# A change to a kernel

A Trainium2 kernel in raw Bass. Each change is traced through the code before it is run; then its result is given, and at the end why.

## The inputs

From the reference program:

~~~python
D_MODEL = 1024
BATCH = 1
SEQ = 512
DEPTH = 1
HEAD_DIM = 64
RWKV_HEADS = 16
RWKV_DIM = RWKV_HEADS * HEAD_DIM
DECAY_LORA = 64
AAA_LORA = 64
GATE_LORA = 160
GN_EPS = HEAD_DIM * 1e-5
RWKV_IN = 3 * RWKV_DIM + DECAY_LORA + AAA_LORA + GATE_LORA
DIL_GROUPS = ((128, 1), (512, 4), (2048, 16))
HEADS_PER_GROUP = 4
ATTN_HEADS = 3 * HEADS_PER_GROUP
ATTN_DIM = ATTN_HEADS * HEAD_DIM
ATTN_OUT_DIM = HEADS_PER_GROUP * HEAD_DIM
IN_SPLITS = (RWKV_DIM, RWKV_DIM, RWKV_DIM, DECAY_LORA, AAA_LORA, GATE_LORA,
             ATTN_DIM, ATTN_DIM, ATTN_DIM, D_MODEL, D_MODEL)
N_IN = RWKV_IN + 3 * ATTN_DIM + 2 * D_MODEL
MEM_LEN = 256
XATTN_HEADS = 4
XATTN_HEAD_DIM = D_MODEL // XATTN_HEADS
FFN_DIM = 4 * D_MODEL
NORM_EPS = 1e-6
DEPTH_2 = 2
F_WIDTH = D_MODEL
F_GROUP_DIM = 128
F_GROUPS = F_WIDTH // F_GROUP_DIM
RET_HEADS = 4
RET_DK = D_MODEL // RET_HEADS
RET_DV = D_MODEL // RET_HEADS
RET_QK = RET_HEADS * RET_DK
RET_V = RET_HEADS * RET_DV
CHUNK = 128
N_MOD = 6
def setup_inputs(seed=0):
    out = dict(first_inputs(seed))
    for name, value in second_inputs(seed + 1).items():
        if name != "x":
            out[name + "_2"] = value
    return out
def setup_inputs(seed=0):
    import zlib
    import numpy as np
    out = dict(_drawn_inputs(seed))
    spreads = {}
    factors = {'norm_mix_g': 3.945,
     'w2': 3.452,
     'a0': 4.133,
     'k_k': 5.35,
     'k_a': 3.173,
     'gn_w': 8.0,
     'gn_b': 8.0,
     'norm_x_g': 8.0,
     'norm_mem_g': 8.0,
     'norm_ffn_g': 3.089,
     'norm1_g_2': 7.319,
     'norm2_g_2': 6.045,
     'conv_b_2': 6.457,
     'final_g_2': 2.843}
    for name, (base, spread) in spreads.items():
        noise = np.random.default_rng([zlib.crc32(name.encode()), seed]).standard_normal(out[name].shape)
        drawn = base * np.exp(spread * noise) if base else spread * noise
        out[name] = __import__('jax').numpy.asarray(drawn.astype(out[name].dtype))
    for name, factor in factors.items():
        out[name] = (out[name] * factor).astype(out[name].dtype)
    return out
~~~

## The kernel

This version passes the check below. Parts that the changes do not touch are left out, as marked.

~~~python
import itertools
from contextlib import ExitStack
import numpy as np
import concourse.bass as bass
from concourse import mybir
P = 128
F32 = mybir.dt.float32
F32R = mybir.dt.float32r
ALU = mybir.AluOpType
ACT = mybir.ActivationFunctionType
AX_X = mybir.AxisListType.X
D = 1024
# ... lines 13 to 16 left out
CH = 64
NC = S // CH
# ... lines 19 to 38 left out
    at, out = 0, {}
# ... lines 40 to 49 left out
TABLE = [("ident", 128), ("ones", 128), ("heads", 128), ("centre", 128), ("strict", 64), ("incl", 64), ("level", 6 * 64),
# ... lines 51 to 62 left out
        self.tiles, self.stages, self.source, self.conv, self.splits, self.gates = [], {}, [], [], {}, {}
# ... lines 64 to 67 left out
    def plain(self, name, weight, layer, col, n, row=0, k=KT, src="A1"):
        start, per = len(self.tiles), UNIT // P
# ... lines 70 to 89 left out
        at = {}
# ... lines 91 to 100 left out
        def add(at, key, weight, col, src, order=range(KT)):
# ... lines 102 to 134 left out
            self.tiles[t]["bank"] = BANKS - 1
    def place(self):
        on, uses, nxt = {}, [0] * BANKS, 0
# ... lines 138 to 168 left out
        p.tiles[t]["bank"] = j % (BANKS - 1)
# ... lines 170 to 182 left out
        p.tiles[t]["bank"] = 3 * j
    for j, t in enumerate(range(*p.stages["x_q"])):
        p.tiles[t]["bank"] = (2, 1, 0, 3)[j % 4]
    p.split("n_ffn", "A1", 8, "x_q")
    before = "x_out"
# ... lines 188 to 191 left out
        before = f"down{c}"
# ... lines 193 to 206 left out
        before = f"ret_out{l}"
# ... lines 208 to 214 left out
def build_program(nc, plan, ap, out):
    tiles, stages, conv, splits = plan.tiles, plan.stages, plan.conv, plan.splits
# ... lines 217 to 230 left out
    with ctx:
# ... lines 232 to 234 left out
        def sem(name):
            if name not in sems:
                sems[name] = ctx.enter_context(nc.semaphore(name))
            return sems[name]
# ... lines 239 to 260 left out
        psum = ctx.enter_context(nc.psum_tensor("bank", [P, 8, 512], F32))
# ... lines 262 to 279 left out
        ident, ones, heads, centring, strict, incl, ident_c, reset, quads = (
            tab(n) for n in ("ident", "ones", "heads", "centre", "strict", "incl", "ident_c", "reset", "quads"))
# ... lines 282 to 295 left out
        AR0 = take(NC, 2, CH)
        GATES_AT = free_at[0]
        HC = NC // 2
        free_at[0] += 4 * S
        TRI, LAB, LAK = (take(HC, 2, CH) for _ in range(3))
        PX, TRIT = (take(NC, CH) for _ in range(2))
        AZ = take(NC, 2, CH)
        KT_, VT_, MRK = (take(HC, 2, CH) for _ in range(3))
        RBB = take(HC, 2 * 2, CH)
        TAZ = take(HC, 2, P)
# ... lines 306 to 312 left out
        AR1 = take(NC, 2, CH)
        MCX = take(NC, CH)
        take(NC * CH)
        BK, KK_, NP_, SC_ = (take(NC, CH) for _ in range(4))
        free_at[0] = 5 * KT * S // 4 + 3 * S
        YT, YSQ, BO1 = (take(S) for _ in range(3))
        arena = main_arena
        ARs, BOs = (AR0, AR1), (BO0, BO1)
# ... lines 321 to 356 left out
        def waves(n, rows=P):
# ... lines 358 to 425 left out
            return tiles[t]["bank"]
        def evacuated(eng, t):
            eng.wait_ge(sem(f"bank_free{bank_of(t)}"), tiles[t]["use"])
        def all_evacuated(eng, stage):
            for t in tiles[stages[stage][1] - 1]["on"].values():
# ... lines 431 to 483 left out
        STEPS = [("aB", "v"), ("bM", "v"), ("X0", "a"), ("P1", "v"), ("kM", "v"), ("D1", "v"), ("tV", "a"),
# ... lines 485 to 487 left out
                 ("scan", "v"), ("Y", "a")]
# ... lines 489 to 495 left out
        def emptied(eng, name, p):
            e, n = EMPTIED[name, p]
            eng.wait_ge(sem("rw_emptied_" + e), n)
        def made(eng, name, p):
            early = 1 if name == "aB" and p else 0
            late = 1 if name == "Y" and p + 1 < PAIRS else 0
# ... lines 502 to 504 left out
        def in_columns(name, p, w):
            return slot_of(name, p)[:, :, 0:4 * w].rearrange("p b (d s) -> p b d s", s=w)
        def by_token(x):
            return x.rearrange("p d h s -> p h d s")
        def by_head(x):
            return x.rearrange("p (d r) s -> p r d s", r=2)
        HALVES = slice(0, CH), slice(CH, P)
        def state(c):
            return SC_[:, c, :] if c > 1 else NP_[:, 0, :]
# ... lines 514 to 635 left out
        def _(pool):
            done = [0]
            def low_weights(end):
                for u in range(done[0], min(end, n_units)):
# ... lines 640 to 649 left out
                    for c in range(0, UNIT, UNIT // 4):
# ... lines 651 to 653 left out
                        ins = nc.gpsimd.tensor_tensor(w_lo[:, k, cols], weights_of(u)[:, cols], w_hi[:, k, cols].bitcast(F32),
# ... lines 655 to 658 left out
                done[0] = max(done[0], min(end, n_units))
# ... lines 660 to 677 left out
        def _(pe):
# ... lines 679 to 773 left out
            def sum_last(name, n=S):
# ... lines 775 to 778 left out
                for c in range(n // P):
                    cols = slice(c * P, (c + 1) * P)
                    nc.tensor.matmul(banks[5][:, c:c + 1], square_sum[:, cols], ones[:, 0:1], start=(c == 0), stop=False,
                                     skip_group_check=True)
                pe.wait_ge(sem("sq_ready"), s + 1)
                for c in range(n // P):
                    cols = slice(c * P, (c + 1) * P)
                    mm = nc.tensor.matmul(banks[5][:, c:c + 1], squares[:, s % 2, cols], ones[:, 0:1], start=False,
                                          stop=True, skip_group_check=True)
                mm.then_inc(sem("sq_used"), 1)
            def sum_half(name, h):
# ... lines 790 to 793 left out
                for c in chunks:
                    nc.tensor.matmul(o[:, c:c + 1], square_sum[:, c * P:(c + 1) * P], ones[:, 0:1],
                                     start=(c == chunks[0]), stop=False, skip_group_check=True)
                pe.wait_ge(sem("sq_ready"), s + 1)
                for c in chunks:
                    mm = nc.tensor.matmul(o[:, c:c + 1], squares[:, s % 2, c * P:(c + 1) * P], ones[:, 0:1],
                                          start=False, stop=True, skip_group_check=True)
                mm.then_inc(sem("sq_used"), 1)
            def sum_first_half(name):
                pe.wait_ge(sem("sq_used"), half_square(name, KT - 1, 0) + 1)
                pe.wait_ge(sem("stats_ready"), requests[0])
                for c in range(TC // 2):
                    mm = nc.tensor.matmul(half_bank(0)[:, c:c + 1], square_sum[:, c * P:(c + 1) * P], ones[:, 0:1],
                                          start=(c == 0), stop=True, skip_group_check=True)
                if name == "final":
                    pe.wait_ge(sem("scaled_sq_used"), FULL + TAIL)
                    for c in range(TC // 2):
                        mm = nc.tensor.matmul(half_bank(0)[:, TC + c:TC + c + 1], scaled_square_sum[:, c * P:(c + 1) * P],
                                              ones[:, 0:1], start=(c == 0), stop=True, skip_group_check=True)
                mm.then_inc(sem("first_half_summed"), 1)
            def sum_second_half(norm):
                sum_half(norm, 1)
                if norm == "final":
# ... lines 817 to 819 left out
                    for c in chunks:
                        nc.tensor.matmul(half_bank(1)[:, TC + c:TC + c + 1], scaled_square_sum[:, c * P:(c + 1) * P],
                                         ones[:, 0:1], start=(c == chunks[0]), stop=False, skip_group_check=True)
                    pe.wait_ge(sem("scaled_sq_ready"), s + 1)
                    for c in chunks:
                        mm = nc.tensor.matmul(half_bank(1)[:, TC + c:TC + c + 1], scaled_squares[:, s % 2, c * P:(c + 1) * P],
                                              ones[:, 0:1], start=False, stop=True, skip_group_check=True)
# ... lines 827 to 857 left out
            def opening_unscaled(name, split):
                t0 = stages[name][0]
                for k in range(KT):
                    for t in range(t0, t0 + 3):
                        tile(t, splits[split][0], only=k)
                    if k == 4:
                        pe.wait_ge(sem("sq_used"), squares_before("ffn") + KT)
                        pe.wait_ge(sem("stats_ready"), requests[0])
                        for c in range(TC):
                            mm = nc.tensor.matmul(banks[5][:, c:c + 1], square_sum[:, c * P:(c + 1) * P], ones[:, 0:1],
                                                  start=(c == 0), stop=True, skip_group_check=True)
# ... lines 869 to 871 left out
            def spread_residual():
                r = requests[0] - 2
                for c in range(TC):
                    mm = nc.tensor.transpose(banks[7][:, c * P:(c + 1) * P],
                                             rsqrt(r + c // 2)[:, c % 2:c % 2 + 1].to_broadcast([P, P]), ident)
                mm.then_inc(sem("residual_spread"), 1)
            def spread(bank, n=S, first=0):
# ... lines 879 to 881 left out
                for c in range(n // P):
                    mm = nc.tensor.transpose(bank[:, c * P:(c + 1) * P],
                                             rsqrt(r)[:, first + c:first + c + 1].to_broadcast([P, P]), ident)
# ... lines 885 to 901 left out
            def gated_stage(name, one, other, done=0):
                for t in range(stages[name][0] + done, stages[name][1]):
# ... lines 904 to 957 left out
            def turn(it):
                pe.wait_ge(sem("att_p"), it + 1)
                pe.wait_ge(sem("att_scored"), min(it + 2, 2 * TC))
                for b, at, w in turned_banks(it):
                    for n in range(at, at + w, P):
                        e, k = divmod(n, att_width(it))
                        mm = nc.tensor.transpose(banks[b][:, n - at:n - at + P], SCS[it % 2][:, e, k:k + P], ident)
                mm.then_inc(sem("att_t"), 1)
            def weigh(it):
                m, c = it // TC, it % TC
                pe.wait_ge(sem("att_turned"), it + 1)
                if c == 0:
                    all_evacuated(pe, f"v{m}")
                if it == TC:
                    pe.wait_ge(sem("tmp_ready"), splits["y_attn"][0] + 1)
                bl = att_blocks(it)
                for n, (g, kc) in enumerate(bl):
                    for e in range(2):
                        at, k = 384 * m + P * g + 64 * e, e * att_width(it) + n * P
                        mm = nc.tensor.matmul(banks[7][64 * e:64 * (e + 1), c * P:(c + 1) * P], VT[:, kc, at:at + 64],
                                              PT[:, k:k + P], start=(n == 0), stop=(n == len(bl) - 1))
                mm.then_inc(sem("att_y"), 1)
            def next_blocks(i, blocks):
                for k in blocks:
                    tile(stages["rkv1"][0] + i, splits["n_mix"][0], only=k)
            slot(0, 0)
            for it in range(2 * TC + 1):
                if it < 2 * TC:
                    scores(it)
                    if it:
                        slot(it, 0)
                else:
                    next_blocks(0, range(0, 2))
                if it:
                    turn(it - 1)
                if it < 2 * TC:
                    slot(it, 1)
                else:
                    next_blocks(0, range(2, 6))
                if it:
                    weigh(it - 1)
                if it < 2 * TC:
                    slot(it, 2)
            pe.wait_ge(sem("ld_masks"), 16)
            def start_group(name, p):
                n = STEP_NO[name, p] - 2
                if n >= 0:
                    emptied(pe, *STEP_AT[n])
                return slot_of(name, p)
            def to_tokens(name, p, lhs, rhs, w=CH):
                o = start_group(name, p)
                for d in range(NC // 2):
                    for h in range(2):
                        for r in range(2):
                            mm = nc.tensor.matmul(o[HALVES[r], h, w * d:w * (d + 1)], lhs(HALVES[h], 2 * d + r),
                                                  rhs(HALVES[h], 2 * d + r), start=True, stop=True)
                mm.then_inc(sem("rw_made"), 1)
            def to_heads(name, p, *terms, w=CH):
                o = start_group(name, p)
                for d in range(NC // 2):
                    for i, (lhs, rhs) in enumerate(terms):
                        for r in range(2):
                            for h in range(2):
                                mm = nc.tensor.matmul(o[HALVES[h], r, w * d:w * (d + 1)], lhs(HALVES[r], d, h),
                                                      rhs(HALVES[r], d, h), start=(i == 0), stop=(i == len(terms) - 1))
                mm.then_inc(sem("rw_made"), 1)
            def turned(name, p, src):
                o = start_group(name, p)
                for d in range(NC // 2):
                    mm = nc.tensor.transpose(o[:, 0, P * d:P * (d + 1)], src[:, P * d:P * (d + 1)], ident)
                mm.then_inc(sem("rw_made"), 1)
            def turned_a(p):
                o = start_group("tA", p)
                for c in range(NC):
                    for rows in HALVES:
                        mm = nc.tensor.matmul(o[rows, 0, CH * c:CH * (c + 1)], ARs[p % 2][rows, c, 0, :], ident_c[rows],
                                              start=True, stop=True)
                mm.then_inc(sem("rw_made"), 1)
            def next_rates(p):
                o = start_group("zz", p)
                pe.wait_ge(sem("lw_landed"), 16 * (p + 2))
                for h, rows in enumerate(HALVES):
# ... lines 1040 to 1062 stand in the diff
            def flat_tokens(x):
                return x.rearrange("p d h s -> p (d h s)")
            def key_sums(b, p):
                pe.wait_ge(sem("rw_kk_sq"), p + 1)
                for c in range(TC):
                    for r, rows in enumerate(HALVES):
                        mm = nc.tensor.matmul(b[rows, 2 * c:2 * c + 2], RK[:, P * c + CH * r:P * c + CH * (r + 1)],
                                              heads[:, 0:P:CH], start=True, stop=True)
                return mm
            def side(name, p):
                if (name, p) not in SIDE_AT:
                    return
                b = banks[7]
                side_free(pe, name, p)
                if name == "zw":
                    pe.wait_ge(sem("lw_landed"), 16 * (p + 1))
                    mm = nc.tensor.matmul(b[:], LW_DA[0:64, :], LORA[0:64, :], start=True, stop=True)
                elif name == "za":
                    mm = nc.tensor.matmul(b[:], LW_DA[64:128, :], LORA[64:128, :], start=True, stop=True)
                elif name == "zg":
                    pe.wait_ge(sem("gate_weights_low"), p + 1)
                    nc.tensor.matmul(b[:], LW_G_HI[:, 0, :], GD_HI[:, 0, :], start=True, stop=False)
                    nc.tensor.matmul(b[:], LW_G_HI[:, 0, :], GD_LO, start=False, stop=False)
                    nc.tensor.matmul(b[:], LW_G_LO, GD_HI[:, 0, :], start=False, stop=False)
                    mm = nc.tensor.matmul(b[:], LW_G_HI[:, 1, :], GD_HI[:, 1, :], start=False, stop=True)
                elif name == "ks":
                    mm = key_sums(b, p)
                elif name == "kb":
                    requests[0] += 1
                    pe.wait_ge(sem("key_scales"), p + 1)
                    for d in range(NC // 2):
                        mm = nc.tensor.transpose(b[:, P * d:P * (d + 1)],
                                                 KEY_SCALES[:, 2 * d:2 * d + 2, :].rearrange("p r s -> p (r s)"), ident)
                    mm.then_inc(sem("spread"), 1)
                    return
                elif name == "bo":
                    pe.wait_ge(sem("rk_low"), p + 1)
                    nc.tensor.matmul(b[:], HEADS_R, RKH, start=True, stop=False)
                    mm = nc.tensor.matmul(b[:], HEADS_R, RKL, start=False, stop=True)
                else:
# ... lines 1103 to 1109 stand in the diff
            next_blocks(0, range(6, KT))
            pe.wait_ge(sem("lora_ready"), 1)
            pe.wait_ge(sem("tmp_ready"), splits["y_attn"][0] + 2)
            side("zw", 0)
            next_blocks(1, range(0, 2))
            side("za", 0)
            next_blocks(1, range(2, 5))
            side("kb", 0)
            next_blocks(1, range(5, KT))
            next_blocks(2, range(KT))
            filler = [t for p in range(PAIRS) for t in beside(p)]
            piece = [0]
            def pieces_until(end, inside=None):
                while piece[0] < min(end, KT * len(filler)):
                    tile(filler[piece[0] // KT], n_mix, only=piece[0] % KT, inside=inside)
                    piece[0] += 1
            def removals(p):
                pe.wait_ge(sem("rw_a"), p + 1)
                pe.wait_ge(sem("rw_b"), p + 1)
                to_tokens("aB", p, lambda rows, c: ARs[p % 2][rows, c, 0, :], lambda rows, c: BK[rows, c, :])
            for p in range(PAIRS):
                due = KT * sum(len(beside(q)) for q in range(p + 1))
                def pieces(n):
                    pieces_until(min(piece[0] + n, due + KT // 2))
                AR = ARs[p % 2]
                more = p + 1 < PAIRS
                def ahead_side(name):
                    if more:
                        side(name, p + 1)
                    else:
                        pieces(1)
                def of(x, a=None, b=None):
                    return lambda rows, d, h: x[rows, d, h, a:b]
                def left(rows, c):
                    return TRIT[rows, c, :]
                def solved(l):
                    turned(f"X{l}", p, flat_tokens(TRI))
                def below(l):
                    to_heads(f"P{l}", p, (of(LAB), of(TRI)))
                def raised(l):
                    emptied(pe, f"P{l}", p)
                    emptied(pe, f"X{l - 1}", p)
                    to_tokens(f"D{l}", p, left, lambda rows, c: PX[rows, c, :])
                def scan_step(b, c):
                    if c == 1:
                        emptied(pe, "N", p)
                    else:
                        pe.wait_ge(sem("rw_state"), p * (NC - 3) + c - 1)
                    for rows in HALVES:
                        mm = nc.tensor.matmul(b[rows, 0, CH * c:CH * (c + 1)], MCX[rows, c, :], state(c)[rows], start=True,
                                              stop=True)
                    mm.then_inc(sem("rw_made" if c == NC - 2 else "rw_stepped"), 1)
                if p == 0:
                    evacuated(pe, stages["rkv1"][0])
                    removals(0)
                pe.wait_ge(sem("rw_ar"), p + 1)
                to_tokens("bM", p, lambda rows, c: BK[rows, c, :], lambda rows, c: AR[rows, c, :, :], P)
                pieces(2)
                emptied(pe, "aB", p)
                solved(0)
                side("bo", p)
                pieces(1)
                emptied(pe, "aB", p)
                emptied(pe, "bM", p)
                below(1)
                pe.wait_ge(sem("rw_kx"), p + 1)
                to_tokens("kM", p, lambda rows, c: KK_[rows, c, :], lambda rows, c: AR[rows, c, :, :], P)
                raised(1)
                pieces(1)
                turned("tV", p, V)
                pieces(1)
                emptied(pe, "D1", p)
                below(2)
                pieces(1)
                emptied(pe, "D1", p)
                solved(1)
                if more:
                    next_rates(p)
                else:
                    pieces(1)
                raised(2)
                pieces(2)
                emptied(pe, "D2", p)
                solved(2)
                emptied(pe, "D2", p)
# ... lines 1195 to 1200 left out
                emptied(pe, "D3", p)
                below(4)
                emptied(pe, "D3", p)
# ... lines 1204 to 1207 left out
                emptied(pe, "kM", p)
                to_heads("Z", p, (of(LAK), of(VT_)))
                pieces(1)
                emptied(pe, "D4", p)
                solved(4)
                pieces(1)
                emptied(pe, "D4", p)
# ... lines 1215 to 1219 left out
                emptied(pe, "D5", p)
# ... lines 1221 to 1225 left out
                emptied(pe, "X5", p)
                emptied(pe, "tA", p)
                emptied(pe, "Z", p)
# ... lines 1229 to 1233 left out
                emptied(pe, "tK", p)
                emptied(pe, "tB", p)
                emptied(pe, "TAX", p)
                to_heads("N", p, (lambda rows, d, h: RBB[rows, d, 2 * h + 1, :], of(TAZ, CH, P)), (of(KT_), of(VT_)))
                emptied(pe, "tB", p)
                emptied(pe, "TAX", p)
                to_heads("RM", p, (of(TAZ, 0, CH), lambda rows, d, h: RBB[rows, d, 2 * h:2 * h + 2, :]), w=P)
# ... lines 1241 to 1254 left out
                y = start_group("Y", p)
                values_inside(y, p)
                emptied(pe, "RM", p)
                emptied(pe, "scan", p)
# ... lines 1259 to 1264 left out
            emptied(pe, "Y", PAIRS - 1)
# ... lines 1266 to 1301 left out
            for hd in range(XH):
# ... lines 1303 to 1308 left out
                for c in range(TC):
                    for n, (k, (a, b)) in enumerate(itertools.product(range(2), HI_LO)):
# ... lines 1311 to 1325 left out
                for m in range(2):
                    for c in range(TC):
                        mm = nc.tensor.transpose(banks[6 + m][:, c * P:(c + 1) * P], XP[:, c, m * P:(m + 1) * P], ident)
# ... lines 1329 to 1334 left out
                for d in range(2):
                    for n, (m, (a, b)) in enumerate(itertools.product(range(2), HI_LO)):
# ... lines 1337 to 1374 left out
            for l in range(LAYERS):
# ... lines 1376 to 1400 left out
                def fourier_tokens(p):
# ... lines 1402 to 1408 left out
                    nc.tensor.matmul(b[:, 0:HALF_WAVES], x[:, 0, :], COS_TOKEN[0], start=True, stop=False, skip_group_check=True)
                    nc.tensor.matmul(b[:, HALF_WAVES:S], x[:, 3, :], SIN_TOKEN, start=False, stop=False, skip_group_check=True)
                    nc.tensor.matmul(b[:, 0:HALF_WAVES], x[:, 1, :], COS_TOKEN[1], start=False, stop=False, skip_group_check=True)
                    nc.tensor.matmul(b, x[:, 2, :], LAST_AND_SIN, start=False, stop=True, skip_group_check=True).then_inc(
# ... lines 1413 to 1506 left out
            for c in range(TC // 2):
                mm = nc.tensor.transpose(banks[6][:, c * P:(c + 1) * P],
                                         rsqrt(len(REQUESTS) - 1)[:, c:c + 1].to_broadcast([P, P]), ident)
            mm.then_inc(sem("spread_again"), 1)
        @block.scalar
        def _(act):
            ahead = [0]
            counts = {}
            def done(ins, signal, wait=False):
                counts[signal] = counts.get(signal, 0) + 1
                ins.then_inc(sem(signal), 1)
                if wait:
                    act.wait_ge(sem(signal), counts[signal])
            def follow(t):
                T = tiles[t]
                again = T["rows"] and tiles[t + 1]["blocks"][0][0] == T["blocks"][0][0]
# ... lines 1523 to 1542 left out
            def take_tile(t, dst, n=S, func=ACT.Copy, scale=1.0, b0=0):
                if t not in NOW[0] and t not in NOW[1] and not tiles[t]["rows"]:
# ... lines 1545 to 1548 left out
            def take_high(t, dst, n=S, scale=1.0):
                if not tiles[t]["rows"]:
                    follow(t)
                tile_done(act, t)
                nc.scalar.activation(dst, banks[bank_of(t)][:, 0:n], ACT.Copy, scale=scale).then_inc(sem("xa_high"), 1)
# ... lines 1554 to 1574 left out
            def square(name, j, src, n=S):
# ... lines 1576 to 1578 left out
                nc.scalar.activation(squares[:, s % 2, 0:n], src, ACT.Square).then_inc(sem("sq_ready"), 1)
            def scaled_square(j, s, cols):
                if s >= 2:
                    act.wait_ge(sem("scaled_sq_used"), s - 1)
                nc.scalar.activation(scaled_squares[:, s % 2, cols], H[:, j, cols], ACT.Square,
                                     scale=prm("g_final", j)).then_inc(sem("scaled_sq_ready"), 1)
            def square_half(name, j, h):
# ... lines 1586 to 1591 left out
                nc.scalar.activation(squares[:, s % 2, half_cols(h)], H[:, j, half_cols(h)], ACT.Square).then_inc(
# ... lines 1593 to 1625 left out
            done(nc.scalar.activation(squares[:, 1, 0:8], tmp[:, 0, 0:8], ACT.Identity), "table_loaded", wait=True)
            act.wait_ge(sem("ld_gain"), 16)
            for j in range(KT):
# ... lines 1629 to 1631 left out
                done(nc.scalar.activation(acts["A2"][:, 0, j, :], H[:, j, :], ACT.Identity, scale=prm("g_mix", j)), "x_high")
# ... lines 1633 to 1667 left out
                        if tiles[t]["rows"]:
# ... lines 1669 to 1676 left out
            def turned_out(it):
# ... lines 1678 to 1682 left out
                done(ins, "att_turned")
            def key_squares(p):
                act.wait_ge(sem("shift_done"), 3 + 3 * p + 2)
                done(nc.scalar.activation(RK, K, ACT.Square, scale=prm("k_k", p)), "rw_kk_sq")
            for it in range(2 * TC):
# ... lines 1688 to 1694 left out
                done(ins, "att_exp")
# ... lines 1696 to 1701 left out
            done(nc.scalar.activation(LORA[0:64, :], LORA[0:64, :], ACT.Tanh), "lora_ready")
            key_squares(0)
            turned_out(2 * TC - 1)
            for i in range(2):
                done(nc.scalar.activation(GD[:, i, :], GD[:, i, :], ACT.Sigmoid), "lora_ready")
            def raw(p, i):
                to_raw(stages[f"rkv{p}"][0] + i, 3 + 3 * p + i)
            def decay_sums(p):
                done(nc.scalar.activation(SW, SW, ACT.Copy, bias=0.5, scale=0.5), "rw_sw")
# ... lines 1711 to 1714 left out
            def key_scales(p):
# ... lines 1716 to 1719 left out
                done(nc.scalar.copy(KEY_SCALES, rsqrt(r).unsqueeze(2).to_broadcast([P, 8, CH])), "key_scales")
            def decays(p, i):
                act.wait_ge(sem("rw_cs"), p + 1)
                dst, src, sign = ((W, CS, 1), (WI, CS, -1), (WX, WX, 1))[i]
                done(nc.scalar.activation(dst, src, ACT.Exp, scale=sign * LOG_DECAY), "rw_w")
            def high_products(p):
                act.wait_ge(sem("rw_rk"), p + 1)
                done(nc.scalar.copy(RKH, RK), "rk_high")
            def high_gate_weights(p):
                act.wait_ge(sem("lw_g_landed"), 16 * (p + 1))
                done(nc.scalar.copy(LW_G_HI, LW_G), "lw_g_high")
# ... lines 1731 to 1737 left out
            done(nc.scalar.copy(GD_HI, GD), "gate_inputs_high")
# ... lines 1739 to 1745 left out
            done(nc.scalar.copy(HEADS_R, heads), "heads_rounded", wait=True)
            high_products(0)
            for p in range(PAIRS):
                more = p + 1 < PAIRS
                if more:
                    if p:
                        made(act, "zz", p - 1)
                    else:
                        side_made(act, "za", 0)
                    act.dma_start(LW_DA, ap["lora_w"][p + 1, :, 0, :]).then_inc(sem("lw_landed"), 16)
                def copied(name, dst, src):
                    made(act, name, p)
                    nc.scalar.activation(dst, src, ACT.Copy).then_inc(sem("rw_emptied_a"), 1)
                def stored(q):
                    act.wait_ge(sem("y_out"), q + 1)
                    act.dma_start(y_scratch[q], YO[:, q % 2, :]).then_inc(sem(f"y_stored{q % 2}"), 16)
                def one_bank(name):
                    return slot_of(name, p)[:, 0, :]
                def turned(name, x):
                    copied(name, x.rearrange("p d h s -> p (d h s)"), one_bank(name))
                def solved(l):
                    copied(f"X{l}", TRIT.rearrange("p c s -> p (c s)"), one_bank(f"X{l}"))
                def next_rates():
                    made(act, "zz", p)
                    z = slot_of("zz", p)
                    nc.scalar.activation(SW, z[:, 0, :], ACT.Tanh, bias=half_bias[:, p + 1:p + 2], scale=0.5)
                    nc.scalar.activation(A_, z[:, 1, :], ACT.Tanh, bias=half_bias[:, 9 + p:10 + p],
                                         scale=0.5).then_inc(sem("rw_emptied_a"), 1)
                    emptied(act, "zz", p)
                    decay_sums(p + 1)
                nxt = beside(p)
                gates = [] if p + 2 < PAIRS else list(enumerate(nxt, 4 * (p + 2 - PAIRS)))
                def gate(i):
                    j, t = gates[i]
                    take_tile(t, GATES[:, j, :], func=ACT.Sigmoid)
                solved(0)
                turned("tV", VT_)
                solved(1)
                if more:
                    next_rates()
                if p:
                    high_gate_weights(p - 1)
                if more:
                    raw(p + 1, 2)
                solved(2)
                if p >= 2:
                    stored(p - 2)
                follow(nxt[0])
                turned("tK", KT_)
                follow(nxt[1])
                solved(3)
                if more:
                    decays(p + 1, 0)
                copied("Z", by_head(AZ[:, :, 1, :]), in_columns("Z", p, CH))
                if more:
                    decays(p + 1, 1)
                solved(4)
                if more:
                    key_squares(p + 1)
                copied("tA", AZ[:, :, 0, :], one_bank("tA").rearrange("p (c s) -> p c s", s=CH))
                if more:
                    decays(p + 1, 2)
                copied("tB", RBB.rearrange("p d i s -> p (d i) s")[:, 1:16:2, :],
                       one_bank("tB").rearrange("p (c s) -> p c s", s=CH))
                solved(5)
                if p:
                    side_made(act, "zg", p - 1)
                    nc.scalar.copy(GATE, banks[7][:]).then_inc(sem("side_emptied"), 1)
                if more:
                    key_scales(p + 1)
                copied("TAX", by_token(TAZ), in_columns("TAX", p, P))
                if not gates:
                    raw(p + 2, 0)
                if p:
                    act.wait_ge(sem("gate_weights_low"), p)
                    act.dma_start(LW_G, ap["lora_w"][p, :, 1:3, :]).then_inc(sem("lw_g_landed"), 16)
                if gates:
                    follow(nxt[3])
                    gate(0)
                    gate(1)
                if more:
                    high_products(p + 1)
                made(act, "Y", p)
                done(nc.scalar.activation(by_token(YSQ.rearrange("p (d h s) -> p d h s", h=2, s=CH)), in_columns("Y", p, CH),
                                          ACT.Square), "rw_ysq")
                copied("Y", by_token(YT.rearrange("p (d h s) -> p d h s", h=2, s=CH)), in_columns("Y", p, CH))
                if gates:
                    gate(2)
                    gate(3)
                if not gates:
                    raw(p + 2, 1)
                follow(nxt[2])
            stored(PAIRS - 2)
            high_gate_weights(PAIRS - 1)
            act.wait_ge(sem("y_stored0"), 16 * PAIRS // 2)
            act.wait_ge(sem("y_stored1"), 16 * (PAIRS // 2 - 1))
            act.dma_start(YB[:, 0:PAIRS - 1, :], y_scratch.rearrange("j p t -> p j t")).then_inc(sem("ld_y"), 16)
            for t in range(*stages["attn_out"]):
                follow(t)
            q = splits["y_rwkv"][0]
            for j, t in enumerate(range(*stages["gate_r"])):
                evacuated(act, stages["attn_out"][0] + j)
                take_tile(t, GATES[:, j, :], func=ACT.Sigmoid)
                high(q + j)
            act.dma_start(MEM, ap["mem"]).then_inc(sem("ld_mem"), 16)
            act.dma_start(H, ap["x"]).then_inc(sem("ld_x"), 16)
            def gates(t_gates, behind=lambda j: None):
                for j, t in enumerate(t_gates):
                    i = counts.get("gate_ready", 0)
                    behind(j - 2)
                    if i >= 2:
                        act.wait_ge(sem("gate_used"), i - 1)
                    follow(t)
                    tile_done(act, t)
                    nc.scalar.activation(gate_buf[:, i % 2, :], banks[bank_of(t)][:], ACT.Sigmoid).then_inc(
                        sem(f"bank_free{bank_of(t)}"), 1)
                    counts["gate_ready"] = i + 1
                    follow(t + 1)
            q = splits["merged"][0]
            for j, t in enumerate(range(*stages["rwkv_out"])):
                follow(t)
                if j:
                    high(q + j - 1)
            high(q + KT - 1)
            act.wait_ge(sem("ld_mem"), 16)
            q = splits["n_mem"][0]
            for i, t in enumerate(range(*stages["mix_out"])):
                follow(t)
                for j in range(2 * (i % 4), 2 * (i % 4) + 2):
                    if i < 4:
                        square("mem", j, MEM[:, j, :], M)
                    else:
                        high(q + j)
            for j, t in enumerate(range(*stages["mem_k"])):
                for i in range(2 * j, min(2 * j + 2, KT)):
                    evacuated(act, stages["mix_out"][0] + i)
                    square("x", i, H[:, i, :])
                take_high(t, KM_HI[:, j, :], M)
            q = splits["n_x"][0]
            def take_memory(t):
                T = tiles[t]
                take_high(t, VM_HI[:, T["token"], T["col"]:T["col"] + T["width"]], T["width"])
            t0, t1 = stages["mem_v"]
            cast_to(tiles[t0]["blocks"][-1][0])
            for j in range(KT // 2):
                if j >= 2:
                    cast_to(VALUE_UNITS[j + 2])
                high(q + j)
            take_together((t0, t0 + 1), take_memory, 3)
            cast_to(VALUE_UNITS[7] + 1)
            for j in range(KT // 2, KT):
                if j == 6:
                    cast_to(VALUE_UNITS[7] + 2)
                high(q + j)
            take_together((t0 + 2, t0 + 3), take_memory, 3)
            def x_query(j):
                take_high(stages["x_q"][0] + j, XQ_HI[:, j % 4, :], scale=1.0 / 16)
            follow(stages["x_q"][0] + 1)
            x_query(0)
            x_query(1)
            for hd in range(XH):
                for c in range(TC):
                    act.wait_ge(sem("x_max"), TC * hd + c - c % 2 + 2)
                    done(nc.scalar.activation(XP[:, c, :], banks[4 + c // 2][:, M * (c % 2):M * (c % 2 + 1)], ACT.Exp,
                                              bias=x_stat[:, c, 0:1], scale=1.0, accum_out=x_stat[:, c, 1:2]), "x_scored")
                if hd + 1 < XH:
                    x_query(2 * hd + 2)
                else:
                    cast_opening("x_out", 4)
# ... lines 1915 to 1917 left out
                for m in range(2):
                    done(nc.scalar.copy(XPT_HI[:, m, :], banks[6 + m][:]), "x_turned")
# ... lines 1920 to 1925 left out
            done(nc.scalar.activation(c_act, prm("c", 0, ADA_CHUNKS), ACT.Silu), "c_ready")
# ... lines 1927 to 1935 left out
            for c, _ in enumerate(chunks_of(FF1)):
                q = splits[f"hidden{c}"][0]
                t0, t1 = stages[f"up{c}"]
                for t in range(t0, t1):
# ... lines 1940 to 1943 left out
                    nc.scalar.activation(tmp[:, (q + t - t0) % 2, :], RELU[:, i % 2, :], ACT.Square).then_inc(
# ... lines 1945 to 1951 left out
            for l in range(LAYERS):
# ... lines 1953 to 1976 left out
                def take_features(p):
# ... lines 1978 to 1981 left out
                    done(nc.scalar.copy(PF[:, p % 2, 2:4, :], banks[5][:, 0:2 * P].rearrange("p (b f) -> p b f", f=P)), "f_sines")
# ... lines 1983 to 2019 left out
                done(nc.scalar.copy(NYQUIST_W, nyquist_raw), "f_rows_rounded")
# ... lines 2021 to 2032 left out
                for i in (0, 2):
                    done(nc.scalar.copy(NYQUIST[32 * i:32 * i + KT, 0:HALF_WAVES], banks[4][0:KT, 0:HALF_WAVES]), "f_rows_high")
                for j in range(KT):
                    follow(FOURIER_TILES[KT * l + j])
                    tile_done(act, FOURIER_TILES[KT * l + j])
                    done(nc.scalar.copy(UF[:, j % 2, 1:S // 2], banks[5 + j % 2][:, 1:S // 2]), "odd_copied")
# ... lines 2039 to 2042 left out
                def take_values(hd):
# ... lines 2044 to 2047 left out
                    for t in range(t0, t0 + TC):
# ... lines 2049 to 2051 left out
                        for i, values in enumerate((RV, RV_NEXT)):
                            src, shift = banks[bank_of(t)][:, 256 * i:256 * (i + 1)], ret_shift[:, TC * i + c:TC * i + c + 1]
                            done(nc.scalar.activation(values[:, c, :], src, ACT.Copy, scale=-1.0 / 256, accum_out=shift),
# ... lines 2055 to 2058 left out
                    done(nc.scalar.copy(RV_HI, RV), "ret_high")
                def take_next_values(hd):
                    act.wait_ge(sem("ret_y"), 2 * (XH * l + hd))
                    done(nc.scalar.copy(RV_HI, RV_NEXT), "ret_high")
                def rotated_high(hd, i, dst, src):
                    act.wait_ge(sem("rotated"), 2 * (XH * l + hd) + i + 1)
                    done(nc.scalar.copy(dst, src), "ret_high")
                for hd in range(XH):
# ... lines 2067 to 2090 left out
                    for i in range(2):
                        act.wait_ge(sem("ret_masked"), TC * n + 2 * i + 2)
                        done(nc.scalar.copy(RP_HI[:, i], RP[:, 2 * i:2 * i + 2, :]), "ret_high")
                    follow(ahead_tiles[1])
                    for d in range(2):
                        act.wait_ge(sem("ret_y"), 2 * n + d + 1)
                        done(nc.scalar.activation(ROT[:, 2 + d, :], banks[6 + d][:], ACT.Square), "ret_sq")
                    for d in range(2):
                        done(nc.scalar.copy(RY[:, d, :], banks[6 + d][:]), "ret_copied")
# ... lines 2100 to 2119 left out
                for c, (a, n) in enumerate(chunks_of(FF2)):
                    t0 = stages[f"ff_in{l}_{c}"][0]
                    q = splits[f"ff{l}_{c}"][0]
                    for j in range(n):
# ... lines 2124 to 2129 left out
                        done(nc.scalar.activation(CONV[:, i % 2, 0, :], CONV[:, i % 2, 0, :], ACT.Gelu), "gelu")
# ... lines 2131 to 2144 left out
            for j in range(POOL_FROM, KT):
                x = H[:, j, half_cols(1)]
                done(nc.scalar.activation(x, x, ACT.Identity, scale=prm("g_out", j)), "y_gained")
# ... lines 2148 to 2154 left out
        def _(dve):
# ... lines 2156 to 2164 left out
                do(make_op(banks[bank_of(t)]), f"bank_free{bank_of(t)}", tiles[t]["use"])
# ... lines 2166 to 2252 left out
            def add_half(name, j, h, scale):
# ... lines 2254 to 2259 left out
                ins = (V_.tensor_tensor(x, x, y, ALU.add) if scale is None else
                       V_.scalar_tensor_tensor(x, y, scale, x, ALU.mult, ALU.add))
                do(ins, *((f"bank_free{bank_of(t)}", tiles[t]["use"]) if h else ("half_taken", half_tile(name, j) + 1)))
# ... lines 2263 to 2451 left out
            def decayed_a(p):
                dve.wait_ge(sem("rw_w"), 3 * p + 3)
                do(V_.scalar_tensor_tensor(ARs[p % 2][:, :, 0, :], by_chunk(K), -1.0, by_chunk(WX), ALU.mult, ALU.mult), "rw_a")
# ... lines 2455 to 2457 left out
            def decayed_r(p):
                dve.wait_ge(sem("rw_w"), 3 * p + 1)
                do(V_.tensor_tensor(ARs[p % 2][:, :, 1, :], by_chunk(R), by_chunk(W), ALU.mult), "rw_ar")
# ... lines 2461 to 2483 left out
            def square_sums(p):
                dve.wait_ge(sem("rw_ysq"), p + 1)
                do(V_.tensor_reduce(norm_sums, YSQ.rearrange("p (g s) -> p g s", s=CH), AX_X, ALU.add))
            def centre_values(p):
                emptied(dve, "tV", p)
                v = VT_.rearrange("p d h s -> p (d h) s")
# ... lines 2490 to 2494 left out
            def normalise(p):
                r = counts["stats_ready"]
                dve.wait_ge(sem("inverse_ready"), r)
                y = YT.rearrange("p (g s) -> p g s", s=CH)
                emptied(dve, "Y", p)
# ... lines 2500 to 2528 left out
            for p in range(PAIRS):
                AR = ARs[p % 2]
                more = p + 1 < PAIRS
                def strictly(name, dst):
                    made(dve, name, p)
                    do(V_.tensor_tensor(by_token(dst), in_columns(name, p, P)[:, :, :, 0:CH], mask(strict), ALU.mult))
                def inclusive(name, dst):
                    do(V_.tensor_tensor(by_token(dst), in_columns(name, p, P)[:, :, :, CH:P], mask(incl), ALU.mult),
                       "rw_emptied_v")
                triangle = by_token(TRI)
                def below(l):
                    made(dve, f"P{l}", p)
                    do(V_.tensor_tensor(by_head(PX), in_columns(f"P{l}", p, CH), mask(level[:, l, :]), ALU.mult),
                       "rw_emptied_v")
                def raised(l):
                    made(dve, f"D{l}", p)
                    do(V_.tensor_tensor(triangle, triangle, in_columns(f"D{l}", p, CH), ALU.add), "rw_emptied_v")
                w_end = w_ends[:, p % 2, :]
                rm = in_columns("RM", p, P)
# ... lines 2548 to 2550 left out
                def scanned(c):
                    last = c == NC - 2
                    if last:
                        made(dve, "scan", p)
                    else:
                        dve.wait_ge(sem("rw_stepped"), p * (NC - 3) + c)
                    do(V_.scalar_tensor_tensor(state(c + 1), slot_of("scan", p)[:, 0, CH * c:CH * (c + 1)],
# ... lines 2558 to 2560 left out
                do(V_.tensor_tensor(triangle, in_columns("aB", p, CH), mask(level[:, 0, :]), ALU.mult))
# ... lines 2562 to 2566 left out
                inclusive("bM", RBB[:, :, 0:4:2, :])
# ... lines 2568 to 2573 left out
                inclusive("kM", MRK)
# ... lines 2575 to 2620 left out
                do(V_.tensor_tensor(by_head(NP_), in_columns("N", p, CH),
# ... lines 2622 to 2653 left out
            scale_back(PAIRS - 1, YSQ)
            attention_out(3, KT)
            dve.wait_ge(sem("ld_y"), 16)
            for j in range(PAIRS):
                if j < PAIRS - 1:
                    do(V_.tensor_copy(tmp[:, (q + j) % 2, :], YB[:, j, :]), "tmp_ready")
                else:
                    finish(PAIRS - 1, YSQ)
# ... lines 2662 to 2928 left out
                       f"bank_free{bank_of(t)}", tiles[t]["use"])
# ... lines 2930 to 3028 left out
def constant_arrays():
# ... lines 3030 to 3033 left out
    same = head[:, None] == head[None, :]
    tables["ident"] = np.eye(P)
# ... lines 3036 to 3168 left out
~~~

## The check

Each version is built for the chip and then run in the instruction-level simulator with its race detector on. The run must end, and the outputs must be finite and agree with the reference within bounds. A version can fail by a data race, a semaphore race, a deadlock, NaN or inf, wrong values, a read of memory that it has not written, or a refusal by the build. The simulator fills memory that was never written with NaN and refuses most reads of bytes that still belong to an earlier tile.

## Change 1, to the kernel above

~~~diff
--- before.py
+++ after.py
@@ -1040,23 +1040,25 @@
                     mm = nc.tensor.matmul(o[:, h, :], LW_DA[rows, :], LORA[rows, :], start=True, stop=True)
                 mm.then_inc(sem("rw_made"), 1)
             def values_inside(o, p):
-                for d in range(NC // 2):
-                    for h in range(2):
-                        for rows in HALVES:
-                            nc.tensor.matmul(o[rows, h, CH * d:CH * (d + 1)], RBB[rows, d, 2 * h, :], TAZ[rows, d, h, CH:P],
-                                             start=d == 0, stop=False, skip_group_check=True)
+                for d0, h in itertools.product(range(0, NC // 2, 2), range(2)):
+                    for d in (d0, d0 + 1):
                         for r, rows in enumerate(HALVES):
-                            mm = nc.tensor.matmul(o[rows, h, CH * d:CH * (d + 1)], MRK[rows, d, h, :], VT_[rows, d, h, :],
-                                                  start=False, stop=2 * d + r == 0, skip_group_check=True)
+                            nc.tensor.matmul(o[HALVES[r ^ d % 2], h, CH * d:CH * (d + 1)], RBB[rows, d, 2 * h, :],
+                                             TAZ[rows, d, h, CH:P], start=d == 0, stop=False, skip_group_check=True)
+                    for d in (d0, d0 + 1):
+                        for r, rows in enumerate(HALVES):
+                            mm = nc.tensor.matmul(o[HALVES[r ^ d % 2], h, CH * d:CH * (d + 1)], MRK[rows, d, h, :],
+                                                  VT_[rows, d, h, :], start=False, stop=2 * d + r == 0, skip_group_check=True)
                 mm.then_inc(sem("rw_inside"), 1)
             def values_of_states(o, p):
                 for d in range(NC // 2):
                     for h, from_rows in enumerate(HALVES):
-                        for r, rows in enumerate(HALVES):
+                        for r in range(2):
                             c = 2 * d + r
                             if c:
-                                mm = nc.tensor.matmul(o[rows, h, CH * d:CH * (d + 1)], ARs[p % 2][from_rows, c, 1, :],
-                                                      state(c)[from_rows], start=False, stop=True, skip_group_check=True)
+                                mm = nc.tensor.matmul(o[HALVES[r ^ d % 2], h, CH * d:CH * (d + 1)],
+                                                      ARs[p % 2][from_rows, c, 1, :], state(c)[from_rows], start=False,
+                                                      stop=True, skip_group_check=True)
                 mm.then_inc(sem("rw_made"), 1)
             def flat(x):
                 return x.rearrange("p c s -> p (c s)")
@@ -1103,7 +1105,10 @@
                     requests[0] += 1
                     pe.wait_ge(sem("spread"), requests[0])
                     for d in range(NC // 2):
-                        mm = nc.tensor.transpose(b[:, P * d:P * (d + 1)], YT[:, P * d:P * (d + 1)], ident)
+                        o = b[:, P * d:P * (d + 1)]
+                        if d % 2:
+                            o = o.rearrange("p (r s) -> p r s", s=CH)[:, ::-1, :]
+                        mm = nc.tensor.transpose(o, YT[:, P * d:P * (d + 1)], ident)
                 mm.then_inc(sem("side_made"), 1)
             n_mix = splits["n_mix"][0]
             key_sums(banks[4], 0).then_inc(sem("first_sums"), 1)
~~~

### Trace

1. The hunks, in order.
- `values_inside`: the loop becomes pairs `(d0, h)`. The RBB·TAZ matmuls for d0 and d0+1 come first, then the MRK·VT_ ones. The output rows become `HALVES[r ^ d % 2]`, while the operand rows stay `rows`. Slot "Y" is touched, and `rw_inside` is unchanged.
- `values_of_states`: the output rows become `HALVES[r ^ d % 2]`; the operands and `rw_made` are unchanged.
- `side`, last branch: for odd d the transpose output in `banks[7]` becomes a `[P, 2, 64]` view with the middle dim reversed. `side_made` is unchanged.

2. Numbers. S = 512 and CH = 64 give NC = 8, so d runs 0..3. Python binds `%` tighter than `^`, so the output half is `r ^ (d % 2)`. The slot is indexed `o[rows, h, cols]`. `in_columns` takes `[:, :, 0:4 * w]`, and `next_rates` writes `o[:, h, :]` with 512 columns, so h selects one of two banks, here called Y0 and Y1. Row tile is the start partition of the operands, `rows`; column tile is the start partition of the output.

3. Issue order, written as (row tile → output partitions, columns).
- Old code, fixed d and h: (0→0:64), (64→64:128), (0→0:64), (64→64:128). Each output half of a bank is written by one row tile only.
- New code, d0=0, h=0, all in Y0:
 m1 (0→0:64, 0:64, start), m2 (64→64:128, 0:64, start), m3 (0→64:128, 64:128), m4 (64→0:64, 64:128), m5 (0→0:64, 0:64), m6 (64→64:128, 0:64), m7 (0→64:128, 64:128), m8 (64→0:64, 64:128).
- The same eight follow in Y1 for h=1. Then d0=2 repeats the pattern with columns 128:192 and 192:256 and no start.

4. Does the new order break accumulation? The Trainium skill, "PSUM — Partial Sum Buffer", states that a first matmul clears the written bits of the whole bank on the quadrants it writes, and that a later matmul without the flag overwrites where a bit is clear and adds where it is set. m1 clears Y0 quadrants 0-1 and m2 clears quadrants 2-3. m3 and m4 land on clear columns 64:128 and overwrite. m5 to m8 add onto m1 to m4 at the same half and columns. For h=1, `start=d == 0` fires again on Y1 and leaves Y0 alone. At d=2 and d=3 the columns are still clear since m1 and m2, so the first term overwrites and the second adds. No start comes after a partial sum in the same bank, so the sums are right on that score.

5. `values_of_states`. For d=0, h=0, r=0 is skipped (c=0) and c=1 goes to 64:128. For d=1, c=2 goes to 64:128 and c=3 to 0:64. The `values_inside` placement for d=1, r=0 is also 64:128 (m3, m7), so each chunk's three terms meet. The row tile here is `from_rows`, fixed by h, and h fixes the bank, so within this function each bank sees one row tile. `mm` is set from c=1 on, and the last matmul, d=3, h=1, c=7, carries `rw_made`.

6. Are the swapped halves undone? Y goes to YT and YSQ through `by_token(...)`, partition for partition. For odd d, partitions 0:64 hold chunk 2d+1 and 64:128 hold chunk 2d. `square_sums` reduces per partition over groups of CH, and `normalise` views YT as `p (g s)`, so a token's statistics stay on its own partition. The rest of `normalise` (lines 2500 to 2528) and of `centre_values` is left out. In the transpose, input partition j becomes output element j of the pattern. With `[:, ::-1, :]`, elements 0:64 go to columns P·d+64 onward and elements 64:128 to columns P·d onward. At d=1, chunk 3 goes to columns 192:256 and chunk 2 to 128:192, which is token order. The highest column at d=3 is 511, inside the bank. The layout is restored.

7. Is the reversed output legal? Dim 0 still steps one partition, the middle step is −64 elements, and the innermost run is 64 fp32 at unit step. Whether the builder accepts a negative step on a transpose output, the Trainium skill does not say, and the printed lines do not settle it. No finding rests on it.

8. Do neighbouring matmuls from different row tiles now write one bank and quadrant? The Trainium skill, "PSUM — Partial Sum Buffer", states that different row tiles may not access one bank at once and that software must order them. Two such writes into one bank × quadrant were measured to raise the collision error at four or more fp32 columns; these have 64. The Trainium skill, "TensorE: Matmul & The Clock Gate", states that matmuls start and end in program order but that those in distinct row groups run concurrently, starting about 4 ns apart. Program order therefore does not keep them apart.
- m2 (row tile 64) and m3 (row tile 0) are adjacent and both write Y0 partitions 64:128, at columns 0:64 and 64:128. Disjoint columns do not separate them: the guard is by bank × quadrant.
- m4 (row tile 64) and m5 (row tile 0) are adjacent and both write Y0 partitions 0:64.
- m6 and m7 repeat the m2, m3 case.
No `pe.wait_ge` stands inside either loop, and the only increment is `mm.then_inc(sem("rw_inside"), 1)` after the last matmul. Nothing orders these pairs, and the first occurs at p=0, d0=0, h=0.

9. Did the old code have this pairing? In old `values_inside` and in `to_heads` the row tile is tied to the output half or to the bank: `o[HALVES[h], r, ...]` with `lhs(HALVES[r], d, h)` sends row tile r to bank r only. `to_tokens` sends row tile h to bank h. `turned_a` and `scan_step` tie row tile to output half. The step from `values_inside` to `values_of_states` does mix row tiles, with `emptied(pe, "RM", p)` and `emptied(pe, "scan", p)` printed after `values_inside`; lines 1259 to 1264 are left out. So the adjacent unordered pair is new with this change.

10. Semaphores. `rw_inside`, `rw_made` and `side_made` each still rise once per call, on the last matmul issued, so no wait count moves and no cycle is added. No new buffer is read, and every column 0:256 of both halves of Y0 and Y1 is written before ScalarE reads it behind `made(act, "Y", p)`.

11. Weighing. Accumulation bits, placement and the undoing transpose all check out, so wrong values are not expected from the arithmetic. A build refusal of the reversed view would come earliest but is only possible and has no printed line behind it. The row-tile conflict of step 8 follows from printed lines and is present on every run, first at m2 and m3 on Y0 partitions 64:128 for p=0. The forecast is a PSUM bank conflict between unordered TensorE writes, reported as a data race.

Verdict before the run: it fails with a data race (chance of passing: 22 in 100).

### Result

The version failed with a data race.

~~~text
PsumBankConflict: PSUM bank conflict (core 0): PE WRITE(bank) and the earlier PE WRITE(bank) both use PSUM bank 3, partitions 64-95, and nothing orders them: the earlier instruction is PE instruction #1428 and engine PE is only synchronized with PE instructions through #1421. PSUM collision: two Tensor Engine matmuls from different row tiles (stationary operands at SBUF partitions 64 and 0, tiling mode 64x64) write the same PSUM bank quadrant (partitions 64-127 and 64-127) without ordering. The PE array runs different row tiles of one tiling mode concurrently; on trn2 this is NRT error 1004 (PSUM_COLLISION) at 4 or more fp32 columns per matmul and silently wrong sums at 1-2 columns.
Prior Instruction I-5820 :  PE Matmult out=[dt.float32@bank_set+263680:[[4096, 64], [1, 64]]] in=[dt.float32@arena_set+1306064:[[20128, 64], [1, 64]], dt.float32@arena_set+1304976:[[20128, 64], [1, 64]]] start_tensor_calc=True stop_tensor_calc=False tile_size=(64, 64) tile_position=(64, 64) 
Current Instruction I-5821 :  PE Matmult out=[dt.float32@bank_set+263744:[[4096, 64], [1, 64]]] in=[dt.float32@arena_set+18128:[[20128, 64], [1, 64]], dt.float32@arena_set+17040:[[20128, 64], [1, 64]]] start_tensor_calc=False stop_tensor_calc=False tile_size=(64, 64) tile_position=(0, 64) 
~~~

## Trying a fix

Step 8 found it: the message's row tiles 64 and 0, both writing bank 3, partitions 64-127, are its m2 and m3. `r ^ d % 2` mixes row tiles within a bank half; `r ^ h` binds each half to one, keeping the crossed placement.

~~~diff
--- before.py
+++ after.py
@@ -1041,12 +1041,12 @@
                 mm.then_inc(sem("rw_made"), 1)
             def values_inside(o, p):
-                for d0, h in itertools.product(range(0, NC // 2, 2), range(2)):
-                    for d in (d0, d0 + 1):
+                for d in range(NC // 2):
+                    for h in range(2):
                         for r, rows in enumerate(HALVES):
-                            nc.tensor.matmul(o[HALVES[r ^ d % 2], h, CH * d:CH * (d + 1)], RBB[rows, d, 2 * h, :],
+                            nc.tensor.matmul(o[HALVES[r ^ h], h, CH * d:CH * (d + 1)], RBB[rows, d, 2 * h, :],
                                              TAZ[rows, d, h, CH:P], start=d == 0, stop=False, skip_group_check=True)
-                    for d in (d0, d0 + 1):
+                    for h in range(2):
                         for r, rows in enumerate(HALVES):
-                            mm = nc.tensor.matmul(o[HALVES[r ^ d % 2], h, CH * d:CH * (d + 1)], MRK[rows, d, h, :],
+                            mm = nc.tensor.matmul(o[HALVES[r ^ h], h, CH * d:CH * (d + 1)], MRK[rows, d, h, :],
                                                   VT_[rows, d, h, :], start=False, stop=2 * d + r == 0, skip_group_check=True)
                 mm.then_inc(sem("rw_inside"), 1)
@@ -1057,5 +1057,5 @@
                             c = 2 * d + r
                             if c:
-                                mm = nc.tensor.matmul(o[HALVES[r ^ d % 2], h, CH * d:CH * (d + 1)],
+                                mm = nc.tensor.matmul(o[HALVES[r ^ h], h, CH * d:CH * (d + 1)],
                                                       ARs[p % 2][from_rows, c, 1, :], state(c)[from_rows], start=False,
                                                       stop=True, skip_group_check=True)
@@ -1106,8 +1106,9 @@
                     pe.wait_ge(sem("spread"), requests[0])
                     for d in range(NC // 2):
-                        o = b[:, P * d:P * (d + 1)]
-                        if d % 2:
-                            o = o.rearrange("p (r s) -> p r s", s=CH)[:, ::-1, :]
-                        mm = nc.tensor.transpose(o, YT[:, P * d:P * (d + 1)], ident)
+                        for h, rows in enumerate(HALVES):
+                            for r in range(2):
+                                at = P * d + CH * (r ^ h)
+                                mm = nc.tensor.matmul(b[rows, at:at + CH], YT[:, P * d + CH * h:P * d + CH * (h + 1)],
+                                                      ident[:, CH * r:CH * (r + 1)], start=True, stop=True)
                 mm.then_inc(sem("side_made"), 1)
             n_mix = splits["n_mix"][0]
~~~

Each half of Y0 and Y1 gets one row tile in `values_inside`, so the reported pair cannot recur. Four neighbouring matmuls use four tiles and four bank halves. The identity matmuls with K=128 put chunk 2d+(r^h) back into token order. Increments stay single. The risks are fp32 rounding in the identity products, left-out lines that may assume the row placement, and the left-out ordering before `values_of_states`; all look moderate. Chance of passing: 83 in 100.

The patched version passed the check.

The run bears out `r ^ h` as a cure: inside `values_inside` each half of Y0 and Y1 has one row tile, with no wait added. It was not run on a chip. The patch gives up the swap by parity of d and the four transposes, replaced by sixteen fp32 identity matmuls; no run tested that hunk alone. The passage to `values_of_states` still rests on left-out lines, as the forecast says.

## Why change 1 failed

The rule that decides the case is in the message and in the Trainium skill, "PSUM — Partial Sum Buffer": different row tiles of one tiling mode must not write one bank × quadrant unordered. Before the change, `o[rows, ...]` tied each output half to one row tile inside `values_inside`, so no wait was needed there. That page reports a measured collision error at four or more fp32 columns, and these matmuls have 64, so the same error is to be expected on a chip (not run on a chip).

The trace in hindsight. Step 8 decided it, and its m2 and m3 are the reported pair. The last sentence of step 4 is too broad: m2 carries a start after m1 in the same bank, and its conclusion holds because m2 clears other quadrants. The doubt of step 7 is settled for the build, which accepted the reversed transpose view; its values were not run to a comparison, and the patched version no longer has the view. The arithmetic of steps 4 to 6 for the swap by parity of d was not compared either. Step 6 rested partly on left-out lines of `normalise` and `centre_values`. Step 9 rested on left-out lines for the passage from `values_inside` to `values_of_states`.

To carry over. When a change reorders tiled matmuls or remaps their output partitions, list for each matmul the operands' start partition, the bank and the output quadrants. Check that no two of one tiling mode with different row tiles share a bank × quadrant, even at disjoint columns, unless a wait or an explicit drain before the later one covers the completion of the earlier one.
